# A change to a kernel

A Trainium2 kernel in Tile. Each change is traced through the code before it is run; then its result is given, and at the end why.

## The inputs

From the reference program:

~~~python
D_MODEL = 1024
BATCH = 1
SEQ = 1024
DEPTH = 1
W_BRANCH = D_MODEL
N_BRANCH = 3
POOL_WINDOWS = (2, 4, 8, 16)
N_POOL_GROUPS = len(POOL_WINDOWS)
POOL_GROUP = W_BRANCH // N_POOL_GROUPS
SHORT_CONV = 3
CONFORMER_CONV = 31
LN_EPS = 1e-5
ALPHA = (2 * DEPTH) ** 0.25
BETA = (8 * DEPTH) ** -0.25
SPLIT_SIZES = (
    W_BRANCH, W_BRANCH,
    W_BRANCH, W_BRANCH, W_BRANCH, W_BRANCH,
    W_BRANCH, W_BRANCH, W_BRANCH,
    N_BRANCH * D_MODEL,
)
IN_COLS = int(sum(SPLIT_SIZES))
SPLIT_IDX = [int(v) for v in np.cumsum(SPLIT_SIZES)[:-1]]
kernel_name = "gated_parallel_pool_shortconv_conformer_trunk"
_drawn_inputs = setup_inputs
def setup_inputs(seed: int = 0) -> dict:
    key = jax.random.key(seed)
    ks = jax.random.split(key, 20)
    L, D, W = DEPTH, D_MODEL, W_BRANCH
    n = lambda k, shp, s: jax.random.normal(k, shp, jnp.float32) * s
    return {
        "x": n(ks[0], (BATCH, SEQ, D), 1.0),
        "c": n(ks[1], (BATCH, D), 1.0),
        "w_ada": n(ks[2], (L, D, 3 * D), 0.5 * D ** -0.5),
        "b_ada": n(ks[3], (L, 3 * D), 0.02),
        "w_in": n(ks[4], (L, D, IN_COLS), D ** -0.5),
        "b_in": n(ks[5], (L, IN_COLS), 0.02),
        "pool_w": n(ks[6], (L, N_POOL_GROUPS, POOL_GROUP, POOL_GROUP), POOL_GROUP ** -0.5),
        "pool_scale": 1.0 + n(ks[7], (L, W), 0.1),
        "sc_w": n(ks[8], (L, SHORT_CONV, W), SHORT_CONV ** -0.5),
        "sc_b": n(ks[9], (L, W), 0.02),
        "cf_w": n(ks[10], (L, CONFORMER_CONV, W), CONFORMER_CONV ** -0.5),
        "cf_b": n(ks[11], (L, W), 0.02),
        "cf_ln_g": 1.0 + n(ks[12], (L, W), 0.05),
        "cf_ln_b": n(ks[13], (L, W), 0.02),
        "w_branch": n(ks[14], (L, N_BRANCH, W, D), BETA * W ** -0.5),
        "w_out": n(ks[15], (L, D, D), BETA * D ** -0.5),
        "ln_g": 1.0 + n(ks[16], (L, D), 0.05),
        "ln_b": n(ks[17], (L, D), 0.02),
    }
def setup_inputs(seed=0):
    import zlib
    import numpy as np
    out = dict(_drawn_inputs(seed))
    spreads = {}
    factors = {'b_ada': 8.0,
     'b_in': 8.0,
     'pool_scale': 8.0,
     'sc_b': 64.0,
     'cf_w': 2.97,
     'cf_b': 24.2,
     'cf_ln_g': 44.42,
     'cf_ln_b': 64.0,
     'ln_b': 2.881}
    for name, (base, spread) in spreads.items():
        noise = np.random.default_rng([zlib.crc32(name.encode()), seed]).standard_normal(out[name].shape)
        drawn = base * np.exp(spread * noise) if base else spread * noise
        out[name] = __import__('jax').numpy.asarray(drawn.astype(out[name].dtype))
    for name, factor in factors.items():
        out[name] = (out[name] * factor).astype(out[name].dtype)
    return out
~~~

## The kernel

This version passes the check below.

~~~python
from collections import deque
from contextlib import ExitStack
import concourse.bass as bass
import concourse.tile as tile
from concourse import mybir
from concourse._compat import with_exitstack
from concourse.masks import make_identity
F32 = mybir.dt.float32
F32R = mybir.dt.float32r
AF = mybir.ActivationFunctionType
ALU = mybir.AluOpType
PSUM = bass.MemoryType.PSUM
DRAM = bass.MemoryType.DRAM
P = 128
D = 1024
S = 1024
NT = D // P
HALF = 512
EPS = 1e-5
ALPHA = 2.0 ** 0.25
WINDOWS = (2, 4, 8, 16)
K31 = 31
BIG_SLOTS = 43
RAW_BUFS = 2
SPLIT_BUFS = 5
TAPS = 3
C_AV, C_AG, C_BB, C_BC, C_BH, C_BG, C_CA, C_CB, C_CG, C_M = (i * D for i in range(10))
@with_exitstack
def kernel_body(
    ctx: ExitStack,
    tc: tile.TileContext,
    x, c, w_ada, b_ada, w_in, b_in, pool_w, pool_scale, sc_w, sc_b,
    cf_w, cf_b, cf_ln_g, cf_ln_b, w_branch, w_out, ln_g, ln_b,
    out,
):
    nc = tc.nc
    x, out = x[0], out[0]
    w_ada, w_in, w_branch, w_out = w_ada[0], w_in[0], w_branch[0], w_out[0]
    const = ctx.enter_context(tc.tile_pool(name="const", bufs=1))
    big = ctx.enter_context(tc.tile_pool(name="big", bufs=BIG_SLOTS))
    wraw = ctx.enter_context(tc.tile_pool(name="wraw", bufs=RAW_BUFS))
    wspl = ctx.enter_context(tc.tile_pool(name="wspl", bufs=SPLIT_BUFS))
    small = ctx.enter_context(tc.tile_pool(name="small", bufs=4))
    ps_main = ctx.enter_context(tc.tile_pool(name="ps_main", bufs=3, space=PSUM))
    ps_misc = ctx.enter_context(tc.tile_pool(name="ps_misc", bufs=2, space=PSUM))
    dram = ctx.enter_context(tc.tile_pool(name="dram", bufs=1, space=DRAM))
    def slot(name, dt=F32):
        return big.tile([P, D], dt, tag="big", name=name)
    def main_ps(name):
        return ps_main.tile([P, D], F32, tag="main", name=name)
    def misc_ps(name):
        return ps_misc.tile([P, HALF], F32, tag="misc", name=name)
    def f32(ap):
        return ap.bitcast(F32)
    marks = {}
    def after(late, early):
        tc.add_manual_dep(
            late.ins, early.ins.name,
            mybir.DependencyInfo(mybir.DependencyClass.NoSync, mybir.DependencyReason.DATA),
            reason="slot order",
        )
        return late
    def split(hi, lo, src, mark=None):
        first = nc.scalar.activation(hi, src, AF.Identity)
        if mark is not None:
            after(first, mark)
        nc.vector.tensor_tensor(out=lo, in0=src, in1=f32(hi), op=ALU.subtract)
    def mm3(ps, wh, wl, rh, rl, start, stop):
        nc.tensor.matmul(ps, wl, rh, start=start, stop=False)
        nc.tensor.matmul(ps, wh, rl, start=False, stop=False)
        nc.tensor.matmul(ps, wh, rh, start=False, stop=stop)
    ident = const.tile([P, P], F32, name="ident")
    make_identity(nc, ident)
    ones = const.tile([P, P], F32, name="ones")
    nc.gpsimd.memset(ones, 1.0)
    mean_w = const.tile([P, P], F32, name="mean_w")
    nc.gpsimd.memset(mean_w, 1.0 / D)
    mean_r = const.tile([P, P], F32R, name="mean_r")
    nc.vector.tensor_copy(out=mean_r, in_=mean_w)
    neg_half = const.tile([P, NT], F32, name="neg_half")
    nc.gpsimd.memset(neg_half, -0.5)
    inv_cnt = const.tile([P, 16], F32, name="inv_cnt")
    for t in range(16):
        nc.gpsimd.memset(inv_cnt[:, t : t + 1], 1.0 / (t + 1))
    def rows_of(vec):
        return vec.rearrange("(r p) -> r p", p=P)
    def columns(name, parts, q, cols=None):
        n = sum(a.shape[0] for a in parts)
        rows = slot(f"{name}_rows")[:n, :P]
        at = 0
        for a in parts:
            q.dma_start(out=rows[at : at + a.shape[0], :], in_=a)
            at += a.shape[0]
        if cols is None:
            cols = const.tile([P, n], F32, name=name)
        ps = misc_ps(f"{name}_ps")
        nc.tensor.transpose(ps[:, :n], rows, ident[:n, :n])
        nc.vector.tensor_copy(out=cols, in_=ps[:, :n])
        return cols
    ada_cols = columns("ada_cols", [rows_of(c[0]), rows_of(b_ada[0][: 2 * D])], nc.scalar)
    c_sig = const.tile([P, NT], F32, name="c_sig")
    nc.scalar.activation(c_sig, ada_cols[:, :NT], AF.Sigmoid)
    c_act = const.tile([P, NT], F32, name="c_act")
    nc.vector.tensor_mul(c_act, ada_cols[:, :NT], c_sig)
    u_hi = [slot(f"uh{k}", F32R) for k in range(NT)]
    u_lo = [slot(f"ul{k}", F32R) for k in range(NT)]
    def rstd_of(name, var, n=1):
        r = small.tile([P, n], F32, tag=f"rstd{n}", name=name)
        nc.vector.tensor_scalar_add(r, var, EPS)
        nc.gpsimd.tensor_tensor(out=r, in0=r, in1=neg_half[:, :n], op=ALU.pow)
        return r
    def stats_of(name, t):
        st = small.tile([P, 2, 6], F32, tag="st", name=f"st_{name}")
        for h in range(2):
            nc.vector.bn_stats(out=st[:, h, :], in_=t[:, h * HALF : (h + 1) * HALF])
        mv = small.tile([P, 2], F32, tag="mv", name=f"mv_{name}")
        nc.vector.bn_aggr(out=mv, in_=st.rearrange("p a b -> p (a b)"))
        return mv
    xn = []
    def ln0(i):
        t = slot(f"x{i}")
        nc.sync.dma_start(out=t, in_=x[i * P : (i + 1) * P, :])
        mv = stats_of(f"x{i}", t)
        r = rstd_of(f"r{i}", mv[:, 1:2])
        nmr = small.tile([P, 1], F32, tag="nmr", name=f"nmr{i}")
        nc.vector.tensor_scalar(
            out=nmr, in0=mv[:, 0:1], scalar1=r, scalar2=-1.0, op0=ALU.mult, op1=ALU.mult
        )
        nc.scalar.activation(t, t, AF.Identity, bias=nmr, scale=r)
        xn.append(t)
    def ada_load(k):
        raw = []
        for s in range(2):
            lo = s * D + k * P
            t = slot(f"ada{s}_{k}").rearrange("p (k c) -> p k c", c=P)
            nc.sync.dma_start(out=t, in_=w_ada[:, lo : lo + P].rearrange("(k p) c -> p k c", p=P))
            raw.append(t)
        return raw
    def ada_mod(k, raw):
        ps = misc_ps(f"mod{k}")
        for s in range(2):
            acc = small.tile([P, P], F32, tag="acc", name=f"acc{k}_{s}", bufs=2)
            nc.scalar.activation(acc, raw[s][:, 0, :], AF.Identity, scale=c_act[:, 0:1])
            for kk in range(1, NT):
                nc.vector.scalar_tensor_tensor(
                    out=acc, in0=raw[s][:, kk, :], scalar=c_act[:, kk : kk + 1], in1=acc,
                    op0=ALU.mult, op1=ALU.add,
                )
            nc.tensor.matmul(ps[:, s : s + 1], acc, ones[:, 0:1], start=True, stop=True)
        mod = small.tile([P, 2], F32, tag="mod", name=f"mod{k}", bufs=8)
        b = ada_cols[:, NT:].rearrange("p (s k) -> p s k", s=2)[:, :, k]
        nc.vector.tensor_add(mod, ps[:, :2], b)
        nc.vector.tensor_scalar_add(mod[:, 1:2], mod[:, 1:2], 1.0)
        return mod
    def make_u(k, h, mod):
        ps = misc_ps(f"tr{k}_{h}")
        for i in range(4):
            nc.tensor.transpose(
                ps[:, i * P : (i + 1) * P], xn[4 * h + i][:, k * P : (k + 1) * P], ident
            )
        sl = slice(h * HALF, (h + 1) * HALF)
        t = slot(f"ut{k}_{h}")[:, :HALF]
        nc.scalar.activation(t, ps, AF.Identity, bias=mod[:, 0:1], scale=mod[:, 1:2])
        nc.vector.tensor_copy(out=u_hi[k][:, sl], in_=t)
        nc.vector.tensor_tensor(
            out=u_lo[k][:, sl], in0=t, in1=f32(u_hi[k][:, sl]), op=ALU.subtract
        )
    class Job:
        def __init__(self, name, src, rhs, after, run=None):
            self.name, self.src, self.rhs, self.after = name, src, rhs, after
            self.run_own = run
        def load(self):
            self.raw = wraw.tile([P, D], F32, tag="raw", name=f"raw_{self.name}")
            n = self.src.shape[0] // P
            width = n * self.src.shape[1]
            self.width = width
            nc.sync.dma_start(
                out=self.raw[:, :width].rearrange("p (k c) -> p k c", k=n),
                in_=self.src.rearrange("(k p) c -> p k c", p=P),
            )
        def split(self):
            self.w = []
            for at in range(0, self.width, HALF):
                w = wspl.tile([P, 2, HALF], F32R, tag="w", name=f"w_{self.name}_{at}")
                split(w[:, 0], w[:, 1], self.raw[:, at : at + HALF])
                self.w.append(w)
        def run(self):
            if self.run_own is not None:
                self.run_own(self.w)
                return
            ps = main_ps(f"ps_{self.name}")
            rh, rl = self.rhs()
            for k in range(NT):
                w, ks = self.w[k // 4], slice(k % 4 * P, (k % 4 + 1) * P)
                for h in range(2):
                    sl = slice(h * HALF, (h + 1) * HALF)
                    mm3(
                        ps[:, sl], w[:, 0, ks], w[:, 1, ks],
                        rh[k][:, sl], rl[k][:, sl], k == 0, k == NT - 1,
                    )
            self.after(ps)
    jobs = []
    def proj(col, after):
        jobs.append(
            Job(f"p{col}", w_in[:, col : col + P], lambda: (u_hi, u_lo), after)
        )
    def bias(col):
        return bin_cols[:, col // P : col // P + 1]
    def silu(name, ps, col):
        t = slot(name)
        nc.scalar.activation(t, ps, AF.Sigmoid, bias=bias(col))
        nc.vector.scalar_tensor_tensor(
            out=t, in0=ps, scalar=bias(col), in1=t, op0=ALU.add, op1=ALU.mult
        )
        return t
    def split_slots(name, src, mark=None):
        hi, lo = slot(f"{name}h", F32R), slot(f"{name}l", F32R)
        split(hi, lo, src, mark)
        return hi, lo
    conv_todo = deque()
    conv = {"n": 0, "sum": None}
    h_dram = [dram.tile([P, S], F32, name=f"h_dram{j}") for j in range(NT)]
    def c_pair(j):
        keep = {}
        def after_b(ps):
            col = C_CB + j * P
            keep["s"] = slot(f"cs{j}")
            nc.scalar.activation(keep["s"], ps, AF.Sigmoid, bias=bias(col))
        def after_a(ps):
            col = C_CA + j * P
            g = keep["s"]
            nc.vector.scalar_tensor_tensor(
                out=g, in0=ps, scalar=bias(col), in1=g, op0=ALU.add, op1=ALU.mult
            )
            conv_todo.append([j, g, None, 0])
        proj(C_CB + j * P, after_b)
        proj(C_CA + j * P, after_a)
    def conv_step(n):
        while n > 0 and conv_todo:
            item = conv_todo[0]
            j, g, h, s = item
            w = cfw_cols[:, (K31 - 1 - s) * NT + j : (K31 - 1 - s) * NT + j + 1]
            if s == 0:
                h = item[2] = slot(f"h{j}")
                nc.scalar.activation(h, g, AF.Identity, bias=vec("cf_b", j), scale=w)
            else:
                nc.vector.scalar_tensor_tensor(
                    out=h[:, s:], in0=g[:, : S - s], scalar=w, in1=h[:, s:],
                    op0=ALU.mult, op1=ALU.add,
                )
                n -= 1
            item[3] = s + 1
            if s == K31 - 1:
                conv_todo.popleft()
                if conv["sum"] is None:
                    conv["sum"] = slot("hsum")
                    nc.vector.tensor_copy(out=conv["sum"], in_=h)
                else:
                    nc.vector.tensor_add(conv["sum"], conv["sum"], h)
                nc.gpsimd.dma_start(out=h_dram[j], in_=h)
                conv["n"] += 1
    pooled, pps, y = {}, {}, {}
    def a_v(ct):
        col = C_AV + ct * P
        def after(ps):
            w = WINDOWS[ct // 2]
            v = slot(f"v{ct}")
            nc.scalar.activation(v, ps, AF.Identity, bias=bias(col))
            s, step = v, 1
            while step < w:
                n = slot(f"s{ct}_{step}")
                nc.scalar.copy(n[:, :step], s[:, :step])
                nc.vector.tensor_add(n[:, step:], s[:, step:], s[:, : S - step])
                s, step = n, 2 * step
            head = small.tile([P, 16], F32, tag="head", name=f"head{ct}", bufs=2)
            nc.vector.tensor_mul(head[:, : w - 1], s[:, : w - 1], inv_cnt[:, : w - 1])
            nc.vector.scalar_tensor_tensor(
                out=s, in0=s, scalar=1.0 / w, in1=v, op0=ALU.mult, op1=ALU.subtract
            )
            nc.vector.tensor_sub(s[:, : w - 1], head[:, : w - 1], v[:, : w - 1])
            pooled[ct] = split_slots(f"pool{ct}", s)
        proj(col, after)
    sg_a = {}
    def a_g(ct):
        col = C_AG + ct * P
        def after(ps):
            sg_a[ct] = silu(f"sga{ct}", ps, col)
        proj(col, after)
    def a_pool(g):
        def run(w):
            wv = w[0].rearrange("p s (i o) -> p s i o", i=2)
            for o in range(2):
                ct = 2 * g + o
                ps = main_ps(f"pool_ps{ct}")
                for i in range(2):
                    for h in range(2):
                        sl = slice(h * HALF, (h + 1) * HALF)
                        ph, pl = pooled[2 * g + i]
                        mm3(
                            ps[:, sl], wv[:, 0, i, o * P : (o + 1) * P],
                            wv[:, 1, i, o * P : (o + 1) * P], ph[:, sl], pl[:, sl], i == 0, i == 1,
                        )
                t = sg_a.pop(ct)
                nc.vector.scalar_tensor_tensor(
                    out=t, in0=ps, scalar=vec("pool_scale", ct), in1=t, op0=ALU.mult, op1=ALU.mult
                )
                y[ct] = split_slots(f"ya{ct}", t)
        jobs.append(Job(f"pool{g}", pool_w[0][g], None, None, run=run))
    def b_tile(ct):
        keep = {}
        def after_c(ps):
            keep["c"] = slot(f"bc{ct}")
            nc.scalar.activation(keep["c"], ps, AF.Identity, bias=bias(C_BC + ct * P))
        def after_h(ps):
            g = keep["c"]
            nc.vector.scalar_tensor_tensor(
                out=g, in0=ps, scalar=bias(C_BH + ct * P), in1=g, op0=ALU.add, op1=ALU.mult
            )
            a = keep["a"] = slot(f"ba{ct}")
            nc.scalar.activation(
                a, g, AF.Identity, bias=vec("sc_b", ct), scale=vec("sc_w", 2 * NT + ct)
            )
            for s in (1, 2):
                nc.vector.scalar_tensor_tensor(
                    out=a[:, s:], in0=g[:, : S - s], scalar=vec("sc_w", (2 - s) * NT + ct),
                    in1=a[:, s:], op0=ALU.mult, op1=ALU.add,
                )
        def after_b(ps):
            a = keep["a"]
            nc.vector.scalar_tensor_tensor(
                out=a, in0=ps, scalar=bias(C_BB + ct * P), in1=a, op0=ALU.add, op1=ALU.mult
            )
        def after_g(ps):
            a = keep["a"]
            t = silu(f"bg{ct}", ps, C_BG + ct * P)
            nc.vector.tensor_mul(t, t, a)
            y[ct] = split_slots(f"yb{ct}", t)
        proj(C_BC + ct * P, after_c)
        proj(C_BH + ct * P, after_h)
        proj(C_BB + ct * P, after_b)
        proj(C_BG + ct * P, after_g)
    def c_norm():
        while conv_todo:
            conv_step(K31)
        hs = conv["sum"]
        sh, sl_ = split_slots("hsum", hs, marks["z"])
        ps = main_ps("mean_ps")
        for h in range(2):
            sl = slice(h * HALF, (h + 1) * HALF)
            nc.tensor.matmul(ps[:, sl], mean_r, sl_[:, sl], start=True, stop=False)
            nc.tensor.matmul(ps[:, sl], mean_r, sh[:, sl], start=False, stop=True)
        mean = slot("mean")
        nc.scalar.copy(mean, ps)
        hs = []
        q = None
        for j in range(NT):
            t = slot(f"hc{j}")
            after(nc.sync.dma_start(out=t, in_=h_dram[j]), marks["z"])
            nc.vector.tensor_sub(t, t, mean)
            sq = slot(f"sq{j}")
            nc.scalar.activation(sq, t, AF.Square)
            if q is None:
                q = sq
            else:
                nc.vector.tensor_add(q, q, sq)
            hs.append(t)
        vps = misc_ps("var_ps")
        for i in range(NT):
            nc.tensor.matmul(
                vps[:, i : i + 1], q[:, i * P : (i + 1) * P], mean_w[:, 0:1], start=True, stop=True
            )
        r = rstd_of("c_rstd", vps[:, :NT], NT)
        ps = main_ps("rstd_ps")
        dgs = slot("diag")
        for i in range(NT):
            dg = dgs[:, i * P : (i + 1) * P]
            nc.vector.tensor_scalar_mul(dg, ident, r[:, i : i + 1])
            nc.tensor.matmul(ps[:, i * P : (i + 1) * P], ones, dg, start=True, stop=True)
        rb = slot("rstd_b")
        nc.scalar.copy(rb, ps)
        return hs, rb
    c_state = {}
    def c_g(ct):
        def after(ps):
            if ct == 0:
                c_state["h"], c_state["r"] = c_norm()
            hs, rb = c_state["h"], c_state["r"]
            sg = silu(f"cg{ct}", ps, C_CG + ct * P)
            n = hs[ct]
            nc.vector.tensor_mul(n, n, rb)
            s2 = slot(f"cw{ct}")
            lnb, lng = vec("cf_ln_b", ct), vec("cf_ln_g", ct)
            nc.scalar.activation(s2, n, AF.Sigmoid, bias=lnb, scale=lng)
            nc.scalar.activation(n, n, AF.Identity, bias=lnb, scale=lng)
            nc.vector.tensor_mul(n, n, s2)
            nc.vector.tensor_mul(n, n, sg)
            y[ct] = split_slots(f"yc{ct}", n)
        proj(C_CG + ct * P, after)
    m, m_hi, m_lo = {}, {}, {}
    def merge(b):
        gates = {}
        def gate(d):
            col = C_M + b * D + d * P
            def after(ps):
                gates[d] = slot(f"g{b}_{d}")
                marks["u_done"] = nc.scalar.activation(gates[d], ps, AF.Sigmoid, bias=bias(col))
            proj(col, after)
        def z(d):
            def after(ps):
                g = gates.pop(d)
                nc.vector.tensor_mul(g, ps, g)
                if b == 0:
                    m[d] = g
                    return
                marks["z"] = nc.vector.tensor_add(m[d], m[d], g)
            jobs.append(
                Job(
                    f"z{b}_{d}", w_branch[b][:, d * P : (d + 1) * P],
                    lambda: ([y[k][0] for k in range(NT)], [y[k][1] for k in range(NT)]), after,
                )
            )
        gate(0)
        gate(1)
        for d in range(NT):
            z(d)
            if d + 2 < NT:
                gate(d + 2)
    N_BRANCH = 3
    c_pair(0)
    for g in range(4):
        a_v(2 * g)
        a_v(2 * g + 1)
        a_g(2 * g)
        a_g(2 * g + 1)
        a_pool(g)
        if g % 2 == 1:
            c_pair((g + 1) // 2)
    n0 = len(jobs)
    merge(0)
    tail = jobs[n0:]
    del jobs[n0:]
    for i, job in enumerate(tail):
        jobs.append(job)
        if i == 7:
            c_pair(3)
    c_pair(4)
    for ct in range(NT):
        b_tile(ct)
        if ct in (2, 5, 7):
            c_pair({2: 5, 5: 6, 7: 7}[ct])
    merge(1)
    for ct in range(NT):
        c_g(ct)
    n_c = len(jobs)
    merge(2)
    jobs[0].load()
    mods = {}
    raws = {}
    for i in range(4):
        ln0(i)
    for k in range(NT):
        raws[k] = ada_load(k)
        if k < 4:
            ln0(4 + k)
        if k == 1:
            jobs[0].split()
            jobs[1].load()
        if k == 3:
            jobs[1].split()
            jobs[2].load()
        mods[k] = ada_mod(k, raws[k])
        make_u(k, 0, mods[k])
        if k >= 3:
            for kk in [k - 3] if k < NT - 1 else range(k - 3, NT):
                make_u(kk, 1, mods[kk])
    sh, sc = rows_of, None
    bin_cols = columns("bin_cols", [rows_of(b_in[0])], nc.gpsimd)
    names = [
        ("pool_scale", rows_of(pool_scale[0])),
        ("sc_w", sc_w[0].rearrange("j (r p) -> (j r) p", p=P)),
        ("sc_b", rows_of(sc_b[0])),
        ("cf_b", rows_of(cf_b[0])),
        ("cf_ln_g", rows_of(cf_ln_g[0])),
        ("cf_ln_b", rows_of(cf_ln_b[0])),
    ]
    vec_cols = columns("vec_cols", [a for _, a in names], nc.gpsimd)
    base, at = {}, 0
    for n, a in names:
        base[n] = at
        at += a.shape[0]
    def vec(n, i):
        return vec_cols[:, base[n] + i : base[n] + i + 1]
    cfw = cf_w[0].rearrange("j (r p) -> (j r) p", p=P)
    nr = K31 * NT // 2
    cfw_cols = const.tile([P, 2 * nr], F32, name="cfw_cols")
    for i in range(2):
        sl = slice(i * nr, (i + 1) * nr)
        columns(f"cfw{i}", [cfw[sl, :]], nc.gpsimd, cfw_cols[:, sl])
    final = {}
    gate_dram = dram.tile([1, D], F32, name="gate_dram")
    def gate_row(kk):
        raw = wraw.tile([P, D], F32, tag="raw", name=f"rawg{kk}")
        nc.sync.dma_start(out=raw, in_=w_ada[kk * P : (kk + 1) * P, 2 * D :])
        if kk == 0:
            final["acc"] = slot("gacc")
            nc.scalar.activation(final["acc"], raw, AF.Identity, scale=c_act[:, 0:1])
            return
        acc = final["acc"]
        nc.vector.scalar_tensor_tensor(
            out=acc, in0=raw, scalar=c_act[:, kk : kk + 1], in1=acc, op0=ALU.mult, op1=ALU.add
        )
        if kk == NT - 1:
            row = slot("gate_row")[0:1, :]
            nc.gpsimd.dma_start(out=row, in_=b_ada[0:1, 2 * D :])
            for h in range(2):
                sl = slice(h * HALF, (h + 1) * HALF)
                ps = misc_ps(f"gate_ps{h}")
                nc.tensor.matmul(ps[0:1, :], ones[:, 0:1], acc[:, sl], start=True, stop=True)
                nc.vector.tensor_add(row[:, sl], row[:, sl], ps[0:1, :])
            nc.gpsimd.dma_start(out=gate_dram, in_=row)
    wo = {}
    def gate_load():
        final["gate"] = slot("gate_b")
        after(nc.sync.dma_start(out=final["gate"], in_=gate_dram[0].partition_broadcast(P)), marks["u_done"])
    def wout_prep(k):
        raw = wraw.tile([P, D], F32, tag="raw", name=f"rawo{k}")
        after(nc.sync.dma_start(out=raw, in_=w_out[k * P : (k + 1) * P, :]), marks["u_done"])
        nc.vector.tensor_mul(raw, raw, final["gate"])
        wo[k] = split_slots(f"wo{k}", raw)
    for i in range(2):
        if not hasattr(jobs[i], "raw"):
            jobs[i].load()
        if not hasattr(jobs[i], "w"):
            jobs[i].split()
    n_jobs = len(jobs)
    for i, job in enumerate(jobs):
        if i + 2 < n_jobs and not hasattr(jobs[i + 2], "raw"):
            jobs[i + 2].load()
        if i + 1 < n_jobs and not hasattr(jobs[i + 1], "w"):
            jobs[i + 1].split()
        job.run()
        conv_step(TAPS)
        if 6 <= i < 6 + NT:
            gate_row(i - 6)
        if i == n_jobs - 3:
            gate_load()
            for d in range(NT - 2):
                m_hi[d], m_lo[d] = split_slots(f"m{d}", m[d])
        if i >= n_jobs - 2:
            d = i - n_jobs + NT
            m_hi[d], m_lo[d] = split_slots(f"m{d}", m[d])
        if i >= n_jobs - 3:
            for k in ((0, 1), (2, 3, 4), (5, 6, 7))[i - n_jobs + 3]:
                wout_prep(k)
    g_b, b_b = slot("ln_g_b"), slot("ln_b_b")
    after(nc.gpsimd.dma_start(out=g_b, in_=ln_g[0].partition_broadcast(P)), marks["z"])
    after(nc.gpsimd.dma_start(out=b_b, in_=ln_b[0].partition_broadcast(P)), marks["z"])
    for i in range(NT):
        ts_ = slice(i * P, (i + 1) * P)
        xt = slot(f"xr{i}")
        after(nc.sync.dma_start(out=xt, in_=x[ts_, :]), marks["z"])
        ps = main_ps(f"out_ps{i}")
        st = small.tile([P, 2, 6], F32, tag="st", name=f"st_o{i}")
        for h in range(2):
            sl = slice(h * HALF, (h + 1) * HALF)
            for k in range(NT):
                mm3(
                    ps[:, sl], m_hi[k][:, ts_], m_lo[k][:, ts_],
                    wo[k][0][:, sl], wo[k][1][:, sl], k == 0, k == NT - 1,
                )
            nc.vector.scalar_tensor_tensor(
                out=xt[:, sl], in0=xt[:, sl], scalar=ALPHA, in1=ps[:, sl], op0=ALU.mult, op1=ALU.add
            )
            nc.vector.bn_stats(out=st[:, h, :], in_=xt[:, sl])
        mv = small.tile([P, 2], F32, tag="mv", name=f"mv_o{i}")
        nc.vector.bn_aggr(out=mv, in_=st.rearrange("p a b -> p (a b)"))
        r = rstd_of(f"ro{i}", mv[:, 1:2])
        for h in range(2):
            sl = slice(h * HALF, (h + 1) * HALF)
            nc.vector.scalar_tensor_tensor(
                out=xt[:, sl], in0=xt[:, sl], scalar=mv[:, 0:1], in1=g_b[:, sl],
                op0=ALU.subtract, op1=ALU.mult,
            )
            nc.vector.scalar_tensor_tensor(
                out=xt[:, sl], in0=xt[:, sl], scalar=r, in1=b_b[:, sl], op0=ALU.mult, op1=ALU.add
            )
            nc.sync.dma_start(out=out[ts_, sl], in_=xt[:, sl])
_INS = [
    "x", "c", "w_ada", "b_ada", "w_in", "b_in", "pool_w", "pool_scale", "sc_w", "sc_b",
    "cf_w", "cf_b", "cf_ln_g", "cf_ln_b", "w_branch", "w_out", "ln_g", "ln_b",
]
_OUTS = [((1, S, D), "float32")]
def kernel(**inputs):
    import numpy as _np
    import concourse.bacc as _bacc
    import concourse.tile as _tile
    from concourse import mybir as _mybir
    from concourse.bass_utils import run_bass_kernel_spmd as _run
    nc = _bacc.Bacc("TRN2", target_bir_lowering=False, num_devices=1)
    arrays, args = {}, []
    for name in _INS:
        a = _np.ascontiguousarray(inputs[name])
        arrays[f"in_{name}_dram"] = a
        args.append(nc.dram_tensor(f"in_{name}_dram", a.shape, _mybir.dt.from_np(a.dtype), kind="ExternalInput").ap())
    for i, (shape, dtype) in enumerate(_OUTS):
        dt = _mybir.dt.from_np(_np.dtype(dtype))
        args.append(nc.dram_tensor(f"out_{i}_dram", shape, dt, kind="ExternalOutput").ap())
    with _tile.TileContext(nc) as tc:
        kernel_body(tc, *args)
    r = _run(nc, [arrays], core_ids=[0])
    return r.results[0]["out_0_dram"]
~~~

## The check

Each version is built for the chip and then run in the instruction-level simulator with its race detector on. The run must end, and the outputs must be finite and agree with the reference within bounds. A version can fail by a data race, a semaphore race, a deadlock, NaN or inf, wrong values, a read of memory that it has not written, or a refusal by the build. The simulator fills memory that was never written with NaN and refuses most reads of bytes that still belong to an earlier tile. Tile gives a tile its slot at its first write; tiles of one tag take their slots in the order in which the code first writes them, while other ready work may be reordered; a deadlock over slots is found when the kernel is built. The race detector takes semaphore waits and drains, with what follows from them, as order. Queue order serves between TensorE's matmuls and transposes, except in the row-tile case below; on another engine it does not order a compute instruction's write after an earlier compute instruction's read, whatever the distance. It also counts as data races, when nothing orders them, two engines on one PSUM bank and 32-partition quadrant, reads included; two matmuls from different row tiles of one tiling mode into one bank and quadrant; and two Pool instructions in which different Q7 cores both read or both write the same 16 partitions, the cores being counted from each operand's start partition. A wait on an engine's compute instruction covers its earlier compute instructions. Most reads of SBUF or PSUM bytes last written under another tensor's name are refused, padding included.

## Change 1, to the kernel above

~~~diff
--- before.py
+++ after.py
@@ -20,10 +20,15 @@
 ALPHA = 2.0 ** 0.25
 WINDOWS = (2, 4, 8, 16)
 K31 = 31
-BIG_SLOTS = 43
+def HI_ACT(k, h):
+    return True
+BIG_SLOTS = 44
 RAW_BUFS = 2
-SPLIT_BUFS = 5
-TAPS = 3
+SPLIT_BUFS = 4
+TAPS = 4
+PAIR_EVERY = 6
+C_STAGE = 4
+C_YS = (0, 1, 1, 2, 2, 3, 3, 4)
 C_AV, C_AG, C_BB, C_BC, C_BH, C_BG, C_CA, C_CB, C_CG, C_M = (i * D for i in range(10))
 @with_exitstack
 def kernel_body(
@@ -60,11 +65,9 @@
             reason="slot order",
         )
         return late
-    def split(hi, lo, src, mark=None):
-        first = nc.scalar.activation(hi, src, AF.Identity)
-        if mark is not None:
-            after(first, mark)
-        nc.vector.tensor_tensor(out=lo, in0=src, in1=f32(hi), op=ALU.subtract)
+    def split(hi, lo, src):
+        nc.scalar.activation(hi, src, AF.Identity)
+        marks["split"] = nc.vector.tensor_tensor(out=lo, in0=src, in1=f32(hi), op=ALU.subtract)
     def mm3(ps, wh, wl, rh, rl, start, stop):
         nc.tensor.matmul(ps, wl, rh, start=start, stop=False)
         nc.tensor.matmul(ps, wh, rl, start=False, stop=False)
@@ -102,6 +105,8 @@
     nc.scalar.activation(c_sig, ada_cols[:, :NT], AF.Sigmoid)
     c_act = const.tile([P, NT], F32, name="c_act")
     nc.vector.tensor_mul(c_act, ada_cols[:, :NT], c_sig)
+    ada_b = ada_cols[:, NT:]
+    nc.vector.tensor_scalar_add(ada_b[:, NT:], ada_b[:, NT:], 1.0)
     u_hi = [slot(f"uh{k}", F32R) for k in range(NT)]
     u_lo = [slot(f"ul{k}", F32R) for k in range(NT)]
     def rstd_of(name, var, n=1):
@@ -128,30 +133,33 @@
         )
         nc.scalar.activation(t, t, AF.Identity, bias=nmr, scale=r)
         xn.append(t)
+    ada_src = w_ada.rearrange("(k p) (s d) -> p s k d", p=P, s=3)
     def ada_load(k):
         raw = []
-        for s in range(2):
-            lo = s * D + k * P
-            t = slot(f"ada{s}_{k}").rearrange("p (k c) -> p k c", c=P)
-            nc.sync.dma_start(out=t, in_=w_ada[:, lo : lo + P].rearrange("(k p) c -> p k c", p=P))
-            raw.append(t)
+        for q in range(2):
+            t = slot(f"ada{q}_{k}").rearrange("p (s k c) -> p s k c", s=2, c=P)
+            for s in range(2):
+                nc.sync.dma_start(
+                    out=t[:, s], in_=ada_src[:, s, 4 * q : 4 * q + 4, k * P : (k + 1) * P]
+                )
+            raw += [t[:, :, i, :] for i in range(4)]
         return raw
     def ada_mod(k, raw):
         ps = misc_ps(f"mod{k}")
+        acc = small.tile([P, 2, P], F32, tag="acc", name=f"acc{k}", bufs=2)
+        nc.scalar.activation(acc, raw[0], AF.Identity, scale=c_act[:, 0:1])
+        for kk in range(1, NT):
+            nc.vector.scalar_tensor_tensor(
+                out=acc, in0=raw[kk], scalar=c_act[:, kk : kk + 1], in1=acc,
+                op0=ALU.mult, op1=ALU.add,
+            )
         for s in range(2):
-            acc = small.tile([P, P], F32, tag="acc", name=f"acc{k}_{s}", bufs=2)
-            nc.scalar.activation(acc, raw[s][:, 0, :], AF.Identity, scale=c_act[:, 0:1])
-            for kk in range(1, NT):
-                nc.vector.scalar_tensor_tensor(
-                    out=acc, in0=raw[s][:, kk, :], scalar=c_act[:, kk : kk + 1], in1=acc,
-                    op0=ALU.mult, op1=ALU.add,
-                )
-            nc.tensor.matmul(ps[:, s : s + 1], acc, ones[:, 0:1], start=True, stop=True)
+            nc.tensor.matmul(ps[:, s : s + 1], acc[:, s], ones[:, 0:1], start=True, stop=True)
         mod = small.tile([P, 2], F32, tag="mod", name=f"mod{k}", bufs=8)
-        b = ada_cols[:, NT:].rearrange("p (s k) -> p s k", s=2)[:, :, k]
+        b = ada_b.rearrange("p (s k) -> p s k", s=2)[:, :, k]
         nc.vector.tensor_add(mod, ps[:, :2], b)
-        nc.vector.tensor_scalar_add(mod[:, 1:2], mod[:, 1:2], 1.0)
         return mod
+    ut = {}
     def make_u(k, h, mod):
         ps = misc_ps(f"tr{k}_{h}")
         for i in range(4):
@@ -159,9 +167,14 @@
                 ps[:, i * P : (i + 1) * P], xn[4 * h + i][:, k * P : (k + 1) * P], ident
             )
         sl = slice(h * HALF, (h + 1) * HALF)
-        t = slot(f"ut{k}_{h}")[:, :HALF]
+        if h == 0:
+            ut[k] = slot(f"ut{k}")
+        t = ut[k][:, sl]
         nc.scalar.activation(t, ps, AF.Identity, bias=mod[:, 0:1], scale=mod[:, 1:2])
-        nc.vector.tensor_copy(out=u_hi[k][:, sl], in_=t)
+        if HI_ACT(k, h):
+            nc.scalar.activation(u_hi[k][:, sl], t, AF.Identity)
+        else:
+            nc.vector.tensor_copy(out=u_hi[k][:, sl], in_=t)
         nc.vector.tensor_tensor(
             out=u_lo[k][:, sl], in0=t, in1=f32(u_hi[k][:, sl]), op=ALU.subtract
         )
@@ -169,8 +182,12 @@
         def __init__(self, name, src, rhs, after, run=None):
             self.name, self.src, self.rhs, self.after = name, src, rhs, after
             self.run_own = run
-        def load(self):
-            self.raw = wraw.tile([P, D], F32, tag="raw", name=f"raw_{self.name}")
+        def load(self, first=False):
+            self.first = first
+            if first:
+                self.raw = slot(f"raw_{self.name}")
+            else:
+                self.raw = wraw.tile([P, D], F32, tag="raw", name=f"raw_{self.name}")
             n = self.src.shape[0] // P
             width = n * self.src.shape[1]
             self.width = width
@@ -181,24 +198,31 @@
         def split(self):
             self.w = []
             for at in range(0, self.width, HALF):
-                w = wspl.tile([P, 2, HALF], F32R, tag="w", name=f"w_{self.name}_{at}")
+                name = f"w_{self.name}_{at}"
+                if self.first:
+                    w = slot(name, F32R).rearrange("p (s c) -> p s c", s=2)
+                else:
+                    w = wspl.tile([P, 2, HALF], F32R, tag="w", name=name)
                 split(w[:, 0], w[:, 1], self.raw[:, at : at + HALF])
                 self.w.append(w)
+        def part(self, k, h):
+            if not hasattr(self, "ps"):
+                self.ps = main_ps(f"ps_{self.name}")
+            rh, rl = self.rhs()
+            w, ks = self.w[k // 4], slice(k % 4 * P, (k % 4 + 1) * P)
+            sl = slice(h * HALF, (h + 1) * HALF)
+            mm3(
+                self.ps[:, sl], w[:, 0, ks], w[:, 1, ks], rh[k][:, sl], rl[k][:, sl], k == 0, k == NT - 1,
+            )
         def run(self):
             if self.run_own is not None:
-                self.run_own(self.w)
+                self.run_own(self.w[0])
                 return
-            ps = main_ps(f"ps_{self.name}")
-            rh, rl = self.rhs()
-            for k in range(NT):
-                w, ks = self.w[k // 4], slice(k % 4 * P, (k % 4 + 1) * P)
-                for h in range(2):
-                    sl = slice(h * HALF, (h + 1) * HALF)
-                    mm3(
-                        ps[:, sl], w[:, 0, ks], w[:, 1, ks],
-                        rh[k][:, sl], rl[k][:, sl], k == 0, k == NT - 1,
-                    )
-            self.after(ps)
+            if not hasattr(self, "ps"):
+                for k in range(NT):
+                    for h in range(2):
+                        self.part(k, h)
+            self.after(self.ps)
     jobs = []
     def proj(col, after):
         jobs.append(
@@ -213,9 +237,9 @@
             out=t, in0=ps, scalar=bias(col), in1=t, op0=ALU.add, op1=ALU.mult
         )
         return t
-    def split_slots(name, src, mark=None):
+    def split_slots(name, src):
         hi, lo = slot(f"{name}h", F32R), slot(f"{name}l", F32R)
-        split(hi, lo, src, mark)
+        split(hi, lo, src)
         return hi, lo
     conv_todo = deque()
     conv = {"n": 0, "sum": None}
@@ -259,7 +283,9 @@
                     nc.vector.tensor_add(conv["sum"], conv["sum"], h)
                 nc.gpsimd.dma_start(out=h_dram[j], in_=h)
                 conv["n"] += 1
-    pooled, pps, y = {}, {}, {}
+                if conv["n"] == NT:
+                    c_mean()
+    pooled, y = {}, {}
     def a_v(ct):
         col = C_AV + ct * P
         def after(ps):
@@ -288,7 +314,6 @@
         proj(col, after)
     def a_pool(g):
         def run(w):
-            wv = w[0].rearrange("p s (i o) -> p s i o", i=2)
             for o in range(2):
                 ct = 2 * g + o
                 ps = main_ps(f"pool_ps{ct}")
@@ -296,15 +321,15 @@
                     for h in range(2):
                         sl = slice(h * HALF, (h + 1) * HALF)
                         ph, pl = pooled[2 * g + i]
+                        ws = slice((2 * i + o) * P, (2 * i + o + 1) * P)
                         mm3(
-                            ps[:, sl], wv[:, 0, i, o * P : (o + 1) * P],
-                            wv[:, 1, i, o * P : (o + 1) * P], ph[:, sl], pl[:, sl], i == 0, i == 1,
+                            ps[:, sl], w[:, 0, ws], w[:, 1, ws], ph[:, sl], pl[:, sl], i == 0, i == 1,
                         )
                 t = sg_a.pop(ct)
                 nc.vector.scalar_tensor_tensor(
                     out=t, in0=ps, scalar=vec("pool_scale", ct), in1=t, op0=ALU.mult, op1=ALU.mult
                 )
-                y[ct] = split_slots(f"ya{ct}", t)
+                y[0, ct] = split_slots(f"ya{ct}", t)
         jobs.append(Job(f"pool{g}", pool_w[0][g], None, None, run=run))
     def b_tile(ct):
         keep = {}
@@ -334,70 +359,70 @@
             a = keep["a"]
             t = silu(f"bg{ct}", ps, C_BG + ct * P)
             nc.vector.tensor_mul(t, t, a)
-            y[ct] = split_slots(f"yb{ct}", t)
+            y[1, ct] = split_slots(f"yb{ct}", t)
         proj(C_BC + ct * P, after_c)
         proj(C_BH + ct * P, after_h)
         proj(C_BB + ct * P, after_b)
         proj(C_BG + ct * P, after_g)
-    def c_norm():
-        while conv_todo:
-            conv_step(K31)
-        hs = conv["sum"]
-        sh, sl_ = split_slots("hsum", hs, marks["z"])
+    c_state = {}
+    def c_mean():
+        sh, sl_ = split_slots("hsum", conv["sum"])
         ps = main_ps("mean_ps")
         for h in range(2):
             sl = slice(h * HALF, (h + 1) * HALF)
             nc.tensor.matmul(ps[:, sl], mean_r, sl_[:, sl], start=True, stop=False)
             nc.tensor.matmul(ps[:, sl], mean_r, sh[:, sl], start=False, stop=True)
-        mean = slot("mean")
-        nc.scalar.copy(mean, ps)
-        hs = []
-        q = None
-        for j in range(NT):
-            t = slot(f"hc{j}")
-            after(nc.sync.dma_start(out=t, in_=h_dram[j]), marks["z"])
-            nc.vector.tensor_sub(t, t, mean)
-            sq = slot(f"sq{j}")
-            nc.scalar.activation(sq, t, AF.Square)
-            if q is None:
-                q = sq
-            else:
-                nc.vector.tensor_add(q, q, sq)
-            hs.append(t)
+        c_state["mean"] = slot("mean")
+        nc.scalar.copy(c_state["mean"], ps)
+    def c_load(j):
+        t = slot(f"hc{j}")
+        after(nc.sync.dma_start(out=t, in_=h_dram[j]), marks["z"])
+        c_state[j] = t
+    def c_square(j):
+        t = c_state[j]
+        nc.vector.tensor_sub(t, t, c_state["mean"])
+        sq = slot(f"sq{j}")
+        nc.scalar.activation(sq, t, AF.Square)
+        if j == 0:
+            c_state["q"] = sq
+        else:
+            nc.vector.tensor_add(c_state["q"], c_state["q"], sq)
+    def c_rstd():
+        q = c_state["q"]
         vps = misc_ps("var_ps")
         for i in range(NT):
             nc.tensor.matmul(
                 vps[:, i : i + 1], q[:, i * P : (i + 1) * P], mean_w[:, 0:1], start=True, stop=True
             )
-        r = rstd_of("c_rstd", vps[:, :NT], NT)
+        c_state["rstd"] = rstd_of("c_rstd", vps[:, :NT], NT)
+    def c_spread():
         ps = main_ps("rstd_ps")
-        dgs = slot("diag")
         for i in range(NT):
-            dg = dgs[:, i * P : (i + 1) * P]
-            nc.vector.tensor_scalar_mul(dg, ident, r[:, i : i + 1])
+            dg = small.tile([P, 2, P], F32, tag="acc", name=f"diag{i}", bufs=2)[:, 0]
+            nc.vector.tensor_scalar_mul(dg, ident, c_state["rstd"][:, i : i + 1])
             nc.tensor.matmul(ps[:, i * P : (i + 1) * P], ones, dg, start=True, stop=True)
-        rb = slot("rstd_b")
-        nc.scalar.copy(rb, ps)
-        return hs, rb
-    c_state = {}
+        c_state["rb"] = slot("rstd_b")
+        nc.scalar.copy(c_state["rb"], ps)
+    def c_scale(ct):
+        nc.vector.tensor_mul(c_state[ct], c_state[ct], c_state["rb"])
+    def c_y(ct):
+        n, sg = c_state[ct], c_state["sg", ct]
+        lnb, lng = vec("cf_ln_b", ct), vec("cf_ln_g", ct)
+        s2 = slot(f"cw{ct}")
+        first = nc.scalar.activation(s2, n, AF.Sigmoid, bias=lnb, scale=lng)
+        if ct > 0:
+            after(first, marks["y"])
+        nc.scalar.activation(n, n, AF.Identity, bias=lnb, scale=lng)
+        nc.vector.tensor_mul(n, n, s2)
+        nc.vector.tensor_mul(n, n, sg)
+        y[2, ct] = split_slots(f"yc{ct}", n)
+        marks["y"] = marks["split"]
     def c_g(ct):
         def after(ps):
-            if ct == 0:
-                c_state["h"], c_state["r"] = c_norm()
-            hs, rb = c_state["h"], c_state["r"]
-            sg = silu(f"cg{ct}", ps, C_CG + ct * P)
-            n = hs[ct]
-            nc.vector.tensor_mul(n, n, rb)
-            s2 = slot(f"cw{ct}")
-            lnb, lng = vec("cf_ln_b", ct), vec("cf_ln_g", ct)
-            nc.scalar.activation(s2, n, AF.Sigmoid, bias=lnb, scale=lng)
-            nc.scalar.activation(n, n, AF.Identity, bias=lnb, scale=lng)
-            nc.vector.tensor_mul(n, n, s2)
-            nc.vector.tensor_mul(n, n, sg)
-            y[ct] = split_slots(f"yc{ct}", n)
+            c_state["sg", ct] = silu(f"cg{ct}", ps, C_CG + ct * P)
         proj(C_CG + ct * P, after)
     m, m_hi, m_lo = {}, {}, {}
-    def merge(b):
+    def merge(b, AHEAD=2):
         gates = {}
         def gate(d):
             col = C_M + b * D + d * P
@@ -416,64 +441,81 @@
             jobs.append(
                 Job(
                     f"z{b}_{d}", w_branch[b][:, d * P : (d + 1) * P],
-                    lambda: ([y[k][0] for k in range(NT)], [y[k][1] for k in range(NT)]), after,
+                    lambda: ([y[b, k][0] for k in range(NT)], [y[b, k][1] for k in range(NT)]), after,
                 )
             )
-        gate(0)
-        gate(1)
+        for d in range(AHEAD):
+            gate(d)
         for d in range(NT):
             z(d)
-            if d + 2 < NT:
-                gate(d + 2)
-    N_BRANCH = 3
+            if d + AHEAD < NT:
+                gate(d + AHEAD)
+    hooks = {}
+    def hook(i, f, *args):
+        hooks.setdefault(i, []).append((f, args))
     c_pair(0)
+    n_first = len(jobs)
     for g in range(4):
         a_v(2 * g)
         a_v(2 * g + 1)
         a_g(2 * g)
         a_g(2 * g + 1)
         a_pool(g)
-        if g % 2 == 1:
-            c_pair((g + 1) // 2)
-    n0 = len(jobs)
     merge(0)
-    tail = jobs[n0:]
-    del jobs[n0:]
-    for i, job in enumerate(tail):
-        jobs.append(job)
-        if i == 7:
-            c_pair(3)
-    c_pair(4)
     for ct in range(NT):
         b_tile(ct)
-        if ct in (2, 5, 7):
-            c_pair({2: 5, 5: 6, 7: 7}[ct])
+    rest = jobs[n_first:]
+    del jobs[n_first:]
+    j = 1
+    for i, job in enumerate(rest):
+        jobs.append(job)
+        if i % PAIR_EVERY == PAIR_EVERY - 1 and j < NT:
+            c_pair(j)
+            j += 1
+    assert j == NT
+    n_b = len(jobs)
     merge(1)
+    n_c = len(jobs)
     for ct in range(NT):
         c_g(ct)
-    n_c = len(jobs)
     merge(2)
-    jobs[0].load()
-    mods = {}
-    raws = {}
+    for j in range(NT):
+        hook(n_c, c_load, j)
+        hook(n_c + j // 2, c_square, j)
+    hook(n_c + C_STAGE, c_rstd)
+    hook(n_c + C_STAGE + 1, c_spread)
+    for at, ct in zip(C_YS, range(NT)):
+        hook(n_c + C_STAGE + 1 + ct // 3, c_scale, ct)
+        hook(n_c + C_STAGE + 1 + at, c_y, ct)
+    N_FIRST = 3
+    mods, raws, done = {}, {}, set()
+    def first_part(n, k):
+        if (n, k) not in done:
+            done.add((n, k))
+            for h in range(2):
+                jobs[n].part(k, h)
     for i in range(4):
         ln0(i)
+    raws[0] = ada_load(0)
+    for k in range(N_FIRST):
+        jobs[k].load(first=True)
+        if k < 2:
+            ln0(4 + 2 * k)
+            ln0(5 + 2 * k)
+        raws[k + 1] = ada_load(k + 1)
     for k in range(NT):
-        raws[k] = ada_load(k)
-        if k < 4:
-            ln0(4 + k)
-        if k == 1:
-            jobs[0].split()
-            jobs[1].load()
-        if k == 3:
-            jobs[1].split()
-            jobs[2].load()
+        if k + 1 < NT and k + 1 not in raws:
+            raws[k + 1] = ada_load(k + 1)
         mods[k] = ada_mod(k, raws[k])
-        make_u(k, 0, mods[k])
-        if k >= 3:
-            for kk in [k - 3] if k < NT - 1 else range(k - 3, NT):
-                make_u(kk, 1, mods[kk])
-    sh, sc = rows_of, None
+        for h in range(2):
+            make_u(k, h, mods[k])
+        if k < N_FIRST:
+            jobs[k].split()
+        for kk in range(k):
+            for n in range(min(k, N_FIRST)):
+                first_part(n, kk)
+    for n in range(N_FIRST):
+        first_part(n, NT - 1)
     bin_cols = columns("bin_cols", [rows_of(b_in[0])], nc.gpsimd)
     names = [
         ("pool_scale", rows_of(pool_scale[0])),
@@ -525,8 +567,8 @@
     def wout_prep(k):
         raw = wraw.tile([P, D], F32, tag="raw", name=f"rawo{k}")
         after(nc.sync.dma_start(out=raw, in_=w_out[k * P : (k + 1) * P, :]), marks["u_done"])
-        nc.vector.tensor_mul(raw, raw, final["gate"])
-        wo[k] = split_slots(f"wo{k}", raw)
+        wo[k] = slot(f"wo{k}h", F32R), slot(f"wo{k}l", F32R)
+        split(*wo[k], raw)
     for i in range(2):
         if not hasattr(jobs[i], "raw"):
             jobs[i].load()
@@ -540,6 +582,8 @@
             jobs[i + 1].split()
         job.run()
         conv_step(TAPS)
+        for f, args in hooks.get(i, ()):
+            f(*args)
         if 6 <= i < 6 + NT:
             gate_row(i - 6)
         if i == n_jobs - 3:
@@ -568,8 +612,10 @@
                     ps[:, sl], m_hi[k][:, ts_], m_lo[k][:, ts_],
                     wo[k][0][:, sl], wo[k][1][:, sl], k == 0, k == NT - 1,
                 )
-            nc.vector.scalar_tensor_tensor(
-                out=xt[:, sl], in0=xt[:, sl], scalar=ALPHA, in1=ps[:, sl], op0=ALU.mult, op1=ALU.add
+            t = slot(f"og{i}_{h}")[:, :HALF]
+            nc.vector.tensor_mul(t, ps[:, sl], final["gate"][:, sl])
+            nc.vector.scalar_tensor_tensor(
+                out=xt[:, sl], in0=xt[:, sl], scalar=ALPHA, in1=t, op0=ALU.mult, op1=ALU.add
             )
             nc.vector.bn_stats(out=st[:, h, :], in_=xt[:, sl])
         mv = small.tile([P, 2], F32, tag="mv", name=f"mv_o{i}")
~~~

### Trace

1. Hunks in order.
- Constants: `BIG_SLOTS` 44, `SPLIT_BUFS` 4, `TAPS` 4; new `PAIR_EVERY`, `C_STAGE`, `C_YS`.
- `split` loses its mark and records `marks["split"]`.
- The +1 of the scale moves into `ada_cols`.
- `ada_load` and `ada_mod`: layout `p s k c`, `acc` becomes [P,2,P].
- `make_u`: one `ut` slot per k; `u_hi` written by ScalarE.
- `Job`: the first jobs use `big` slots; `part` holds `self.ps` of tag `main`.
- `c_mean` is called from `conv_step`; `a_pool` indexing; `y` keyed by branch.
- `c_norm` is cut into hooks, and the `while conv_todo` drain is removed.
- New job order and prologue.
- The gate multiply moves from `wout_prep` to the output loop.

2. SBUF space. `big` gains 4096 B and `wspl` loses 2·512·4 = 4096 B. Tag `acc` grows from 2×512 B to 2×1024 B, a net +1024 B per partition. Pools hold 44·4096 + 2·4096 + 4·4096 = 204800 B. `const` holds 2048 + 32 + 64 + 96 + 64 + 384 + 256 + 992 = 3936 B. `small` holds acc 2048, st 4×64, mv, nmr, rstd1 and rstd8 4×32 each (512), mod 256, head 128, about 3200 B. The total is about 211936 B against about 212992 B (208 KiB, the Trainium skill, "SBUF — State Buffer"). It fits with about 1 KiB left, subject to padding.

3. Ada values. `ada_src[:, s, 4q:4q+4, kP:(k+1)P]` fills `t[:, s]` for s = 0, 1, so the whole slot is written. `raw[kk]` is [P,2,P] for row block kk = 4q+i, matched with `c_act[:, kk]`. `ada_cols[:, 16:24]` is the scale bias and gets +1 once, before `b` is read. The values agree with the old code.

4. Pool weights. The old `wv` column was i·256 + o·128; the new `(2*i+o)*P` gives the same. `self.w[0]` is the single 512-wide piece.

5. Prologue PSUM. Jobs 0, 1, 2 hold all three `main` slots. Do the k = 0 parts come first? At k=1, job 0 runs kk=0. At k=2, kk=0 gives job 1 and kk=1 gives jobs 0 and 1. At k=3, job 2 runs kk=0, 1, 2 in order. At k=7, kk=6 runs, and the tail adds kk=7. Each half is its own bank with `start` at k==0. A job is split at iteration n and first used at n+1. The prologue otherwise uses `misc` only, and the job loop releases the slots through `after`.

6. Prologue slots. Before the k loop: 8 `xn`, 8 ada, 3 raw, 19 in all. Then come 16 `u`, 6 weight slots, `ut` and further ada, while the ada and raw slots free early. The peak is at most about 8+16+6+8+2 = 40, below 44.

7. Job indices. `c_pair(0)` gives jobs 0 and 1. `rest` has 20 + 16 + 32 = 68 jobs. Pair j follows rest index 6j−1 and occupies jobs 8j and 8j+1, so pair 7 is jobs 56 and 57, and the assert holds. n_b = 2+68+14 = 84, n_c = 100, `c_g` jobs are 100–107, merge(2) is 108–123, n_jobs = 124.

8. Does the convolution finish without the drain? Each item needs 30 counted taps, and pair j is queued at job 8j+1. With 4 taps per job over jobs 8j+1 to 8j+8, 32 ≥ 30, so item j ends at 8j+8. Item 7 ends at job 64, where `conv["n"] == NT` calls `c_mean`. That is well before job 100, so `c_state["mean"]` exists and every `h_dram[j]` is written before `c_load`. The `mean` slot is held from 64 to 103.

9. Hook order. At 100: `c_load(0)`, `c_square(0)`, `c_load(1)`, `c_square(1)`, then loads 2–7. The squares of 2–7 run at 101–103, each after its load. `c_rstd` is at 104 and `c_spread` at 105.
- `c_scale(ct)` is at 105+ct//3: 105,105,105,106,106,106,107,107.
- `c_y(ct)` is at 105+C_YS: 105,106,106,107,107,108,108,109.
- At 105 the list is spread, scale0, y0, scale1, scale2.
- At 106 it is y1, y2, scale3, scale4, scale5.
- At 107 it is y3, y4, scale6, scale7.
Every y follows its scale. `sg[ct]` is made at job 100+ct: y5 and y6 at 108 need 105 and 106, and y7 at 109 needs 107. The merge(2) jobs are gate0 = 108, gate1 = 109, z0 = 110, so all `y[2,k]` exist before z0 reads them.

10. Do the `big` slots suffice in stage C? Fixed: `u` 16, `m` 8, `hc` 8, 32 in all. The gate row lives in DRAM until job 121.
- At 103: mean, q, one sq, sg0–3 give 39.
- At 105: mean and q are freed, sg0–5 and rb give 39. `c_y(0)` adds `cw`, then hi and lo after `cw` and sg are released, so each y is net 0 (−hc −sg +2) with a transient of about +2.
- At 106: sg6 gives 40; at 107: sg7 gives 41, and rb frees after scale7, giving 40.
- At 108: gate0 gives 41, with a transient of 43. At 109: gate1 gives 42; y7 takes `cw` (43), releases `cw` and sg (41), takes hi and lo (43), releases hc (42).
- In merge(2): 16 u + 8 m + 16 y + 2 gates = 42, and each z frees one gate.
The peak of 43 is within 44. The code order of first writes in tag `big` keeps two `cw` from being live together; the `after(first, marks["y"])` edge asks for the same order.

11. Early loads. The `hc` DMAs have no data need beyond `h_dram`, and `marks["z"]` at hook time is the add of z1_7 (job 99), which holds them back until the branch-B `y` tiles are finished. In merge(1), 16 u + 8 m + 16 y + mean + 2 gates = 43. During late `b_tile` 7: 16 + 8 + 14 + mean + bc, ba, bg + 2 = 44 at the worst, with bc already dead after `after_h`, so 43. In merge(0), jobs 22–43: u 16, y 16, and conv g, h, next cs, hsum 4 make 36. m plus gates reach about 8 to 9: `m[d]` is the gate tile itself, and gate d+2 follows z(d). At gate7, all eight gate tiles are live, giving 16+16+8 = 40 plus conv. Pair 5 sits at jobs 40–41. Item 4 ends at 40: hsum, g4, h4, cs5 give 44 at most, and g4 and h4 release without needing a new slot. gacc and gate_row ended by job 13. The count is tight and does not exceed 44.

12. `wspl` with 4 buffers. Each job takes two pieces; job i runs while i+1 is split, so 4 are live. The split for i+2 waits on the matmuls of job i, which were written earlier, so no cycle follows from program order.

13. Diag tiles. `[:, 0]` of an `acc` tile is written by VectorE and read by one matmul; the half `[:, 1]` is never read. The eight matmuls with `start=True` write disjoint columns and none accumulates.

14. Tail. Mathematically (m·W)·gate equals m·(W·gate) per column. `og` is written and read only on `[:, :HALF]`. After `u` is freed (gate7, job 120): m, y 16, m hi/lo 16, wo 16, gate. At 121: m0–5 are split (12, with m0–4 freed; m5 receives its last add at z5 = 121), m6 and m7 2, y 16, gates 2, gate_b 1, wo 4 give 37. At 122: +1 −1 +6 gives 43; at 123 the y tiles free after z7. In the output loop: 16+16+gate+g_b+b_b+xt+og = 37. Extra `xr` loads wait on z7 and could take the free slots early: 35 + 8 xr = 43, which leaves one slot for `og`.

15. Weighing. No unwritten read, wrong index or unordered access follows from the lines. The remaining risk is a slot deadlock at build, at 44 in step 11 and 43 in steps 10 and 14, then the space margin of step 2. The riskiest new access is `c_y(7)` writing `yc7` beside two gates, closed by `after(first, marks["y"])`. The forecast is a pass.

Verdict before the run: it passes the check (chance of passing: 66 in 100).

### Result

The version passed the check.

## Why change 1 passed

A near version deadlocked:

~~~text
DeadlockException: Deadlock detected!
Tile cw7_7683 (needed by I-7684, InstActivation from kernel.py::410) is waiting for a slot of tag 'big' of pool 'big' (bufs=43); all of that tag's slots are held by cg7_7466, g0_0_2475, g0_1_2538, g0_2_2663, g0_3_2915, g0_4_3040, g0_5_3165, g0_6_3417, g0_7_3542, g2_0_7535, g2_1_7612, g2_2_7680, hc0_6936, hc1_6941, hc2_6947, hc3_6949, hc4_6951, hc5_6953, hc6_6955, hc7_6957, uh0_120, uh1_121, uh2_122, uh3_123, uh4_124, uh5_125, uh6_126, uh7_127, ul0_128, ul1_129, ul2_130, ul3_131, ul4_132, ul5_133, ul6_134, ul7_135, yc0h_7328, yc1h_7397, yc2h_7406, yc3h_7475, yc4h_7543, yc5h_7552, yc6h_7620.
[cut]
~~~

From that version to this one (the hunks that bear on the fault; 12 others are left out):

~~~diff
--- before.py
+++ after.py
@@ -23,11 +23,11 @@
 def HI_ACT(k, h):
     return True
-BIG_SLOTS = 43
+BIG_SLOTS = 44
 RAW_BUFS = 2
-SPLIT_BUFS = 5
+SPLIT_BUFS = 4
 TAPS = 4
 PAIR_EVERY = 6
 C_STAGE = 4
-C_YS = (0, 1, 1, 2, 3, 3, 4, 5)
+C_YS = (0, 1, 1, 2, 2, 3, 3, 4)
 C_AV, C_AG, C_BB, C_BC, C_BH, C_BG, C_CA, C_CB, C_CG, C_M = (i * D for i in range(10))
 @with_exitstack
@@ -237,5 +239,5 @@
         return t
     def split_slots(name, src):
-        hi, lo = slot(f"{name}h", F32R), src.bitcast(F32R)
+        hi, lo = slot(f"{name}h", F32R), slot(f"{name}l", F32R)
         split(hi, lo, src)
         return hi, lo
@@ -403,14 +404,18 @@
         c_state["rb"] = slot("rstd_b")
         nc.scalar.copy(c_state["rb"], ps)
+    def c_scale(ct):
+        nc.vector.tensor_mul(c_state[ct], c_state[ct], c_state["rb"])
     def c_y(ct):
-        n = c_state[ct]
-        nc.vector.tensor_mul(n, n, c_state["rb"])
+        n, sg = c_state[ct], c_state["sg", ct]
+        lnb, lng = vec("cf_ln_b", ct), vec("cf_ln_g", ct)
         s2 = slot(f"cw{ct}")
-        lnb, lng = vec("cf_ln_b", ct), vec("cf_ln_g", ct)
-        nc.scalar.activation(s2, n, AF.Sigmoid, bias=lnb, scale=lng)
+        first = nc.scalar.activation(s2, n, AF.Sigmoid, bias=lnb, scale=lng)
+        if ct > 0:
+            after(first, marks["y"])
         nc.scalar.activation(n, n, AF.Identity, bias=lnb, scale=lng)
         nc.vector.tensor_mul(n, n, s2)
-        nc.vector.tensor_mul(n, n, c_state["sg", ct])
-        y[ct] = split_slots(f"yc{ct}", n)
+        nc.vector.tensor_mul(n, n, sg)
+        y[2, ct] = split_slots(f"yc{ct}", n)
+        marks["y"] = marks["split"]
     def c_g(ct):
         def after(ps):
@@ -474,5 +479,5 @@
     for ct in range(NT):
         c_g(ct)
-    merge(2, AHEAD=3)
+    merge(2)
     for j in range(NT):
         hook(n_c, c_load, j)
~~~

The rule comes from the code and from Tile's slot assignment: tiles of tag `big` are first written in code order, so `cw7` needs a free slot while everything waiting on `yc7` stays held.

The message lists 43 holders: 16 `uh`/`ul`, 8 `g0_*`, 8 `hc*`, 7 `yc*h`, `cg7` and three gates, `g2_0` to `g2_2`. There `merge(2, AHEAD=3)` issued gates at jobs 108 to 110, and `C_YS` ending in 5 put `c_y(7)` at job 110, behind the third gate. Gates and `g0_*` wait on the `z` jobs, which read `yc7`, which needs `cw7`. The build gave no program.

Here `C_YS = (0, 1, 1, 2, 2, 3, 3, 4)` puts `c_y(7)` at job 109, and `merge(2)` has two gates out, with `z2_0` at job 110. Held are 16 `u`, 8 `m`, 14 halves of `yc0` to `yc6`, `hc7`, `cg7` and two gates: 42. The separate `lo` slot in `split_slots` replaces a held `hc`, so it adds nothing lasting. `cw7` makes 43, against `BIG_SLOTS = 44`.

The slot count (with `SPLIT_BUFS` cut to 4 for the space) or the earlier `c_y(7)` alone would likely free that slot; not run. The message shows no earlier `cw` holding a slot, so `after(first, marks["y"])` is not what it points to.

On a chip. No chip run of this version is shown, and a pass in the simulator leaves that open.

The trace in hindsight. The forecast was right. Step 10 decided it: 42 held at job 109, 43 with `cw7`. Step 15 credits `after(first, marks["y"])`; the message points to the third gate and the slot count.

False steps:
- Step 10, "a transient of 43" at job 108: 42; each `c_y` adds +1, not "+2".
- Step 11, "so 43" in `b_tile` 7: 42, as `ba` is dead before the split.
- Step 11, "jobs 22–43": merge(0) spans 28–47.
- Steps 11 and 15, "44": gate7 is job 45, with `hsum`, `cs5`, `h5`, giving 43; job 40 holds 42.
- Step 14, "gate7, job 120" and "z5 = 121": gate7 is 121, z5 is 120, so `m0` to `m5` are all freed at job 121.
- Step 14, `xr` loads that "take the free slots early": tiles of tag `big` are first written in code order, so each `xr` after the first follows both `og` tiles of the row block before it.
- Step 11, "about 8 to 9": merge(0) has eight gate tiles in all, so 8 at most.
- Step 12, "Each job takes two pieces": the four `pool` jobs take one.

The result settles the slot and space doubts. Step 2 guessed the padding.

To carry over. When work that shares one pool tag is moved between jobs or a look-ahead depth changes, list the tiles live at the last allocation before the first consumer that frees slots, count look-ahead tiles among them, and check that the total including the temporary fits `bufs`.
